# A change to a kernel

A Trainium2 kernel in Tile. Each change is traced through the code before it is run; then its result is given, and at the end why.

## The inputs

From the reference program:

~~~python
D_MODEL = 1024
BATCH = 1
SEQ = 512
DEPTH = 1
CHUNK = 64
Q_BLOCK = 128
PLE_DIM = 256
D_FF = 4 * D_MODEL
EPS = 1e-6
GLA_HEADS = 4
GLA_DK = D_MODEL // 16
GLA_DV = D_MODEL // 8
GLA_GATE_RANK = 16
GLA_TAU = 16.0
GLA_WIDTH = GLA_HEADS * GLA_DV
MLA_HEADS = 8
MLA_NOPE = 64
MLA_ROPE = 32
MLA_V = 64
MLA_QK = MLA_NOPE + MLA_ROPE
MLA_Q_RANK = 256
MLA_KV_RANK = 128
MLA_WIDTH = MLA_HEADS * MLA_V
ROPE_THETA = 10000.0
D_MIX = GLA_WIDTH + MLA_WIDTH
IN_SPLITS = (GLA_HEADS * GLA_DK, GLA_HEADS * GLA_DK, GLA_WIDTH, GLA_GATE_RANK,
             GLA_WIDTH, MLA_Q_RANK, MLA_KV_RANK, MLA_ROPE)
D_IN = (GLA_HEADS * GLA_DK * 2 + GLA_WIDTH * 2 + GLA_GATE_RANK
        + MLA_Q_RANK + MLA_KV_RANK + MLA_ROPE)
DEPTH_2 = 2
N_MIXERS = 2
POOL_WINDOWS = (2, 4, 8, 16)
POOL_GROUPS = len(POOL_WINDOWS)
POOL_GW = D_MODEL // POOL_GROUPS
N_HEADS = 16
HEAD_DIM = D_MODEL // N_HEADS
LEFT_CHUNKS = 8
BAND_CHUNKS = LEFT_CHUNKS + 1
BAND = BAND_CHUNKS * CHUNK
REL_CLIP = 256
def setup_inputs(seed=0):
    out = dict(first_inputs(seed))
    for name, value in second_inputs(seed + 1).items():
        if name != "x":
            out[name + "_2"] = value
    return out
def setup_inputs(seed=0):
    import zlib
    import numpy as np
    out = dict(_drawn_inputs(seed))
    spreads = {}
    factors = {'gla_gate_b': 2.862,
     'mla_q_norm': 5.756,
     'mla_kv_norm': 3.155,
     'qk_norm_q': 5.426,
     'qk_norm_k': 5.377,
     'ple_norm': 4.417,
     'b_ple_gate': 4.48,
     'mix_norm_2': 5.76,
     'ffn_norm_2': 4.712,
     'pool_b_2': 4.63,
     'attn_q_norm_2': 8.0,
     'attn_k_norm_2': 8.0,
     'attn_rel_bias_2': 8.0,
     'ffn_conv_b_2': 6.759}
    for name, (base, spread) in spreads.items():
        noise = np.random.default_rng([zlib.crc32(name.encode()), seed]).standard_normal(out[name].shape)
        drawn = base * np.exp(spread * noise) if base else spread * noise
        out[name] = __import__('jax').numpy.asarray(drawn.astype(out[name].dtype))
    for name, factor in factors.items():
        out[name] = (out[name] * factor).astype(out[name].dtype)
    return out
~~~

## The kernel

This version passes the check below. Parts that the changes do not touch are left out, as marked.

~~~python
from contextlib import ExitStack
import numpy as np
import concourse.bass as bass
import concourse.tile as tile
from concourse import mybir
from concourse._compat import with_exitstack
F32 = mybir.dt.float32
F32R = mybir.dt.float32r
I32 = mybir.dt.int32
AF = mybir.ActivationFunctionType
OP = mybir.AluOpType
AX = mybir.AxisListType
P = 128
T = 512
NT = T // P
DM = 1024
KD = DM // P
FF1 = 4096
FF2 = 2816
EPS = 1e-6
NEG = -1e30
LEVELS = (64, 32, 16, 8, 4, 2, 1)
WINDOWS = (2, 4, 8, 16)
PW = 144
TWO_PI = 6.283185307179586
RC1 = 6.28125
RC2 = 0.00193500518798828125
RC3 = TWO_PI - RC1 - RC2
MAGIC = 12582912.0
def groups(n):
    k = -(-n // 8)
    size = [n // k + (i < n % k) for i in range(k)]
    at, out = 0, []
    for s in size:
        out.append(list(range(at, at + s)))
        at += s
    return out
G1 = groups(FF1 // P)
G2 = groups(FF2 // P)
COLS = {}
ncol = 0
for _name, _n in (
    ("attn_norm", 8), ("mlp_norm", 8), ("ple_norm", 8), ("b_ple", 8), ("mix0", 8), ("mix1", 8), ("ffn0", 8),
    ("ffn1", 8), ("pool_b", 8), ("pool_s", 8), ("q_norm", 2), ("kv_norm", 1), ("mla_gq", 1), ("mla_gk", 1),
    ("att_gq", 1), ("att_gk", 1), ("cw0", 66), ("cw1", 66), ("cb0", 22), ("cb1", 22),
):
    COLS[_name] = ncol
    ncol += _n
class Pace:
    def __init__(self):
        self.free = dict.fromkeys(("tensor", "vector", "scalar", "gpsimd", "sync"), 0.0)
        self.ready, self.open, self.banks, self.table = {}, {}, [0.0] * 8, None
        self.mine, self.step = set(), 0
    def allot(self, tile):
        self.ready[tile.tensor.name] = self.banks.pop(0)
        self.open[tile.tensor.name] = (0, 0.0)
    def give_up(self, n):
        for name in sorted(self.open, key=lambda k: self.open[k][0])[-n:]:
            self.banks.append(self.open.pop(name)[1])
    @staticmethod
    def size(x):
        return int(np.prod(x.shape[1:]))
    def note(self, engine, op, args, kw):
        aps = [x for x in list(args) + list(kw.values()) if hasattr(x, "tensor") and hasattr(x, "free_size")]
        outs = aps[:1] + ([kw["accum_out"]] if kw.get("accum_out") is not None else [])
        ins = aps[1:] + (aps[:1] if op == "copy_predicated" else [])
        n, m = self.size(outs[0]), max([self.size(x) for x in ins], default=0)
        if engine == "tensor":
# ... lines 69 to 72 left out
            else:
                cost = max(0.214, n / 600) * (0.5 if outs[0].shape[0] == 64 else 1)
        elif engine == "vector":
            fast = op in ("tensor_copy", "tensor_scalar") and all(x.space == "SB" or "SB" in str(x.space) for x in aps)
            cost = 0.068 + (m if op == "tensor_reduce" else n) / (1920 if fast else 960)
            if any(n > 1 and x.free_size() == 1 for x in ins):
                cost += 0.063
        elif engine == "scalar":
            cost = 0.09 + n / 1190 + (0.093 if len(outs) > 1 or hasattr(kw.get("scale"), "tensor") else 0)
        elif engine == "gpsimd":
            cost = 0.23 + 0.165 * n if kw.get("op") == OP.pow else 0.1 + n / (350 if ins else 1400)
        else:
            cost = outs[0].shape[0] * n * 4 / 360e3
        if engine == "scalar":
            f = next((str(x) for x in args if isinstance(x, mybir.ActivationFunctionType)), "")
            if any(f.endswith(x) for x in ("Exp", "Ln", "Sin", "Silu", "Sigmoid")) and f != self.table:
                self.table = f
                cost += 1.28
        needs = ins + [x for x in outs if x.tensor.name not in self.mine or engine != "tensor"]
        start = max([self.free[engine]] + [self.ready.get(x.tensor.name, 0.0) for x in needs])
        if engine == "tensor":
# ... lines 94 to 103 left out
    def __init__(self, pace, name, real):
        self.pace, self.name, self.real = pace, name, real
    def __getattr__(self, op):
        call = getattr(self.real, op)
        def issue(*args, **kw):
            self.pace.note(self.name, op, args, kw)
            return call(*args, **kw)
        return issue
class Engines:
    def __init__(self, pace, nc):
        for name in pace.free:
            setattr(self, name, Engine(pace, name, getattr(nc, name)))
class Norm:
    def __init__(self, gain):
        self.gain, self.xs, self.acc, self.count = gain, [None] * KD, None, 0
        self.ms = self.r = self.R = None
    def has(self, k):
        return lambda: self.xs[k] is not None
    def has_r(self):
        return self.r is not None
    def has_row(self):
        return self.R is not None
class Block:
    NS, N3, NSM = 64, 8, 48
    NW, NL = 4, 3
    AHEAD_M, AHEAD_A = (1, 1), (3, 2)
    SLACK = 0.1
    ROOM = 5
    PM, PG = 2, 3
    DEC, SCT = 1, 2
    HELP = 0.0
    def __init__(self, ctx, tc, a):
        self.pace = Pace()
        self.tc, self.nc, self.a = tc, Engines(self.pace, tc.nc), a
        self.sp = ctx.enter_context(tc.tile_pool(name="sp", bufs=1))
        self.pp = ctx.enter_context(tc.tile_pool(name="pp", bufs=1, space=bass.MemoryType.PSUM))
        ctx.enter_context(tc.manual_schedule())
        self.tasks, self.issued = [], 0
        self.units, self.loaded, self.ready_units = [], {}, {}
        self.n_load = self.n_split = self.n_use = self.n_free = 0
        self.banks = 0
        self.done = set()
    def spawn(self, gen, prio):
        self.issued += 1
        self.tasks.append([(prio, self.issued), gen, None])
        self.step(self.tasks[-1])
    def step(self, task):
        try:
            task[2] = next(task[1])
        except StopIteration:
            self.tasks = [u for u in self.tasks if u is not task]
    def drive(self):
        ready = self.pace.ready
        while self.tasks:
            for t in sorted(self.tasks, key=lambda t: t[0]):
                while callable(t[2]) and t[2]() and t in self.tasks:
                    self.step(t)
            able = [(max([ready.get(x.tensor.name, 0.0) for x in t[2]], default=0.0), t) for t in self.tasks
                    if not callable(t[2])]
            if not able:
                if any(callable(t[2]) and t[2]() for t in self.tasks):
                    continue
                assert not self.tasks, "tasks wait for each other"
                return
            now = self.pace.free["tensor"] + self.SLACK
            best = min([(t[0], t) for at, t in able if at <= now], default=None, key=lambda e: e[0])
            self.step(best[1] if best else min(able, key=lambda e: (e[0], e[1][0]))[1])
    def has(self, what):
        return lambda: what in self.done
    def room(self, most=None):
        most = self.ROOM if most is None else most
        return lambda: self.banks <= most
    def slot(self, name, dt=F32, shape=(P, T)):
        return self.sp.tile(list(shape), dt, tag="s2", bufs=self.NS, name=name)
    def slot3(self, name, dt=F32, shape=(P, 768)):
        return self.sp.tile(list(shape), dt, tag="s3", bufs=self.N3, name=name)
    def small(self, name, n, dt=F32):
        return self.sp.tile([P, 16], dt, tag="sm", bufs=self.NSM, name=name)[:, :n]
    def bank(self, name):
        self.banks += 1
        assert self.banks <= 8
        t = self.pp.tile([P, T], F32, tag="ps", bufs=8, name=name)
        self.pace.allot(t)
        return t
    def free(self, n=1):
        self.banks -= n
        self.pace.give_up(n)
    def col(self, name, i=0, rows=slice(0, P)):
        c = COLS[name] + i
        return self.cols[rows, c:c + 1]
    def load_units(self, most=None):
        while self.n_load < min(self.n_split + self.NL, len(self.units)) and (most is None or self.n_load < most):
            src, cols = self.units[self.n_load]
            t = self.sp.tile([P, 1024], F32, tag="ws", bufs=self.NL, name="ws")
            self.nc.sync.dma_start(t[:, :cols], src)
            self.loaded[self.n_load] = t
            self.n_load += 1
    def split_unit(self):
        self.load_units()
        nc, n = self.nc, self.n_split
        cols = self.units[n][1]
        t = self.loaded.pop(n)
        h = self.sp.tile([P, 1024], F32R, tag="wh", bufs=self.NW, name="wh")
        l = self.sp.tile([P, 1024], F32R, tag="wl", bufs=self.NW, name="wl")
# ... lines 208 to 211 left out
        for cs in (slice(0, cols // 2), slice(cols // 2, cols)):
            nc.scalar.activation(h[:, cs], t[:, cs], AF.Copy)
            self.sub(l[:, cs], t[:, cs], h[:, cs].bitcast(F32))
        self.ready_units[n] = h, l
        self.load_units()
    def splitter(self):
        while self.n_split < len(self.units):
            yield lambda: self.n_split - self.n_free < self.NW
            self.load_units()
            yield [self.loaded[self.n_split]] + ([self.freed_by[self.n_split - self.NW]] if self.n_split >= self.NW else [])
            self.split_unit()
    def unit(self, *shape):
        n = self.n_use
        self.n_use += 1
        yield lambda: n in self.ready_units
        cols = self.units[n][1]
        assert cols == shape[0] * shape[1], (cols, shape)
        self.got = tuple(t[:, :cols].rearrange("p (k n) -> p k n", k=shape[0]) for t in self.ready_units.pop(n))
    def used(self, ps):
        self.freed_by.append(ps)
        self.freed.append(self.pace.ready[ps.tensor.name])
        self.n_free += 1
    def sub(self, out, a, b):
        p = self.pace
        n = p.size(out)
        at = max(p.ready.get(x.tensor.name, 0.0) for x in (out, a, b))
        late = [max(p.free[e], at) + n * c for e, c in (("vector", 1 / 960), ("gpsimd", 1 / 420))]
        (self.nc.gpsimd if late[1] + self.HELP < late[0] else self.nc.vector).tensor_sub(out, a, b)
    def mm3(self, out, a, b, start, stop):
        mm = self.nc.tensor.matmul
        mm(out, a[0], b[0], start=start, stop=False, skip_group_check=True)
        mm(out, a[0], b[1], start=False, stop=False, skip_group_check=True)
        mm(out, a[1], b[0], start=False, stop=stop, skip_group_check=True)
    def hilo(self, name, src, scale=None, rows=P, cols=T):
        nc = self.nc
        h, l = self.slot(name + "h", F32R), self.slot(name + "l", F32R)
        hh, ll = h[:rows, :cols], l[:rows, :cols]
        if scale is None:
            nc.scalar.activation(hh, src, AF.Copy)
            nc.vector.tensor_sub(ll, src, hh.bitcast(F32))
        else:
            nc.scalar.activation(hh, src, AF.Copy, scale=scale)
            nc.vector.scalar_tensor_tensor(ll, src, scale, hh.bitcast(F32), op0=OP.mult, op1=OP.subtract)
        return h, l
    def power(self, name, src, n):
        out = self.small(name, n)
        self.nc.gpsimd.tensor_tensor(out, src, self.mhalf[:, :n], op=OP.pow)
        return out
    def fm(self, ps, unit, acts, at=0, n=None):
        n = n or unit[0].shape[1]
        for k in range(n):
            yield lambda: acts[k] is not None
            yield [*unit, *acts[k]]
            self.mm3(ps, (unit[0][:, at + k], unit[1][:, at + k]), acts[k], k == 0, k == n - 1)
    def tm(self, xs, out):
        for u in range(2):
            yield from self.unit(4, 256)
            unit = self.got
            for k in range(4):
                yield lambda: xs[4 * u + k] is not None
                x = xs[4 * u + k]
                for j in range(NT):
                    if j % 2 == 0:
                        yield [*unit, *x]
                    self.mm3(out[j // 2][:, (j % 2) * 256:(j % 2 + 1) * 256],
                             (x[0][:, j * P:(j + 1) * P], x[1][:, j * P:(j + 1) * P]), (unit[0][:, k], unit[1][:, k]),
                             u + k == 0 and j % 2 == 0, u == 1 and k == 3)
            self.used(out[1])
    def prep(self, norm, d, x, row=True):
        yield [x]
        norm.xs[d] = self.hilo("xs", x, scale=self.col(norm.gain, d))
        self.square(norm, x, row)
    def square(self, norm, x, row=True, late=True):
        nc = self.nc
        sq = self.slot("sq")
        nc.scalar.activation(sq, x, AF.Square)
        if norm.acc is None:
            norm.acc = sq
        else:
            (nc.vector if late and norm.count > 5 else nc.gpsimd).tensor_add(norm.acc, norm.acc, sq)
        norm.count += 1
        if norm.count == KD:
            self.spawn(self.stats(norm, row), 1)
    def stats(self, norm, row):
# ... lines 296 to 298 left out
        ps = self.bank("pst")
# ... lines 300 to 302 left out
        norm.acc = None
        norm.ms = self.small("ms", NT)
        nc.vector.tensor_scalar(norm.ms, ps[:, :NT], 1.0 / DM, EPS, op0=OP.mult, op1=OP.add)
        self.free()
        norm.r = self.power("r", norm.ms, NT)
        if not row:
            return
        yield [norm.r]
        dg = self.slot("dg")
        for j in range(NT):
            nc.vector.tensor_scalar(dg[:, j * P:(j + 1) * P], self.ident, norm.r[:, j:j + 1], None, op0=OP.mult)
        yield self.room(7)
        yield [dg]
        ps = self.bank("psr")
        nc.tensor.matmul(ps, self.ones, dg, start=True, stop=True)
        R = self.slot("R")
        nc.scalar.activation(R, ps, AF.Copy)
        self.free()
        norm.R = R
    def add_to(self, m, ps, after):
        yield [ps]
        self.nc.vector.tensor_add(self.x[m], self.x[m], ps)
        self.free()
        after(m)
    def units_mix(self):
        a = self.a
        u = [(a["w_ckv"][0], 1024), (a["w_cq"][0], 1024), (a["w_cq"][1], 1024), (a["w_misc"][0], 512)]
        u += [(a["w_gqk"][i], 1024) for i in range(4)]
        u += [(a["w_gv"][i], 1024) for i in range(4)] + [(a["w_gr"][i], 1024) for i in range(4)]
        u += [(a["w_out"][i], 1024) for i in range(8)]
        return u
    def mix_start(self, norm):
        nc, a = self.nc, self.a
        xin = []
        def load(d):
            t = self.slot("xin")
            nc.sync.dma_start(t, a["xT"][d])
            xin.append(t)
        def split(d):
            norm.xs[d] = self.hilo("xs", xin[d], scale=self.col(norm.gain, d))
        load(0)
        load(1)
        self.load_units(1)
        for d in range(2, KD):
            load(d)
        self.load_units(2)
        nc.sync.dma_start(self.ident, a["c_ident"])
        self.load_units(3)
        split(0)
        split(1)
        self.split_unit()
        for d in range(2, KD):
            split(d)
        self.split_unit()
        for d in range(KD):
            self.square(norm, xin[d], late=False)
        self.split_unit()
        self.wu_in = []
        for src, n in [(a["w_ukv"][0][:, i * 512:(i + 1) * 512], 512) for i in range(2)] + [
                (a["w_uq"][g][:, k * 384:(k + 1) * 384], 384) for g in range(2) for k in range(2)]:
            t = self.slot("wu")
            nc.sync.dma_start(t[:, :n], src)
            self.wu_in.append((t, n))
        self.gla_m = [self.slot(f"gm{i}", F32R) for i in range(3)]
        tmp = []
        for i, n in enumerate((512, 384, 256)):
            t = self.slot("gmf")
            nc.sync.dma_start(t[:, :n], a["c_decay"][:, 512 * i:512 * i + n] if i < 2 else a["c_decay"][:, 896:1152])
            tmp.append((i, n, t))
        self.mask = self.slot("mask", I32)
        nc.sync.dma_start(self.mask[:, :448], a["c_mask"])
        self.rows = self.slot("rows")
        nc.sync.dma_start(self.rows[:, :192], a["g_rows"].partition_broadcast(P))
        self.w2 = self.rows[:, 192:448]
        nc.sync.dma_start(self.w2[32:49], a["gate_w2"])
        pi, inv = self.small("pi", NT, I32), self.small("inv", 16)
        nc.sync.dma_start(pi, a["pos"])
        nc.sync.dma_start(inv, a["c_freq"].partition_broadcast(P))
        def later():
            yield lambda: norm.count == KD
            yield [t for _, _, t in tmp] + [self.rows, pi, inv]
            for i, n, t in tmp:
                nc.vector.tensor_copy(self.gla_m[i][:, :n], t[:, :n])
            self.gkc = self.small("gkc", 1)
            nc.vector.tensor_mul(self.gkc[:96], self.col("mla_gq", rows=slice(0, 96)),
                                 self.col("mla_gk", rows=slice(0, 96)))
            yield from self.rope_tables(pi, inv)
        return later()
    def rope_tables(self, pi, inv):
        nc, v = self.nc, self.nc.vector
        pf = self.small("pf", NT)
        v.tensor_copy(pf, pi)
# ... lines 395 to 409 left out
        self.rope = {}
        for i, key in enumerate("qk"):
            t = self.slot("rope" + key)
            for m, src in enumerate((c, s)):
                dst = t[:, m * 128:(m + 1) * 128].rearrange("p (j h i) -> p j h i", j=NT, h=2)
                g = self.rows[:, 128 + 32 * i:160 + 32 * i].rearrange("p (h i) -> p h i", h=2)
# ... lines 416 to 420 left out
    def latent(self, i, ps, norm):
        nc, v, s = self.nc, self.nc.vector, self.nc.scalar
        yield [ps]
        if i < 3:
# ... lines 425 to 427 left out
        else:
            t = self.slot("misc")
            s.activation(t[:48], ps[:48], AF.Copy)
            yield norm.has_row
            yield [t, norm.R]
# ... lines 433 to 437 left out
    def lat_stats(self, norm):
        nc, v = self.nc, self.nc.vector
        ps = self.bank("pls")
        for g, tiles in enumerate((self.lat[:1], self.lat[1:])):
            for j in range(NT):
                for i, t in enumerate(tiles):
                    nc.tensor.matmul(ps[:, g * NT + j:g * NT + j + 1], t[2][:, j * P:(j + 1) * P], self.ones[:, :1],
                                     start=i == 0, stop=i == len(tiles) - 1, skip_group_check=True)
        ex = self.small("ex", NT)
        v.tensor_scalar(ex, norm.ms, EPS, None, op0=OP.mult)
# ... lines 448 to 456 left out
    def mla_weights(self):
        out = []
        for t, n in self.wu_in:
            yield [t]
            h, l = self.hilo("wu", t[:, :n], cols=n)
            out.append((h[:, :n], l[:, :n]))
        self.wu, self.wu_in = out, None
    def rotate(self, out, src, tab, j, n):
        v = self.nc.vector
        C, S = (t[:, j] if j is not None else t for t in tab)
# ... lines 467 to 469 left out
        if j is not None:
            C = C[:, None, :].to_broadcast([P, n, 32])
            S = S[:, None, :].to_broadcast([P, n, 32])
# ... lines 473 to 480 left out
        yield [t[2] for t in self.lat]
# ... lines 482 to 484 left out
        ps = self.bank("pkr")
# ... lines 486 to 646 left out
        def finish():
            yield lambda: count[1] == NT
            yield [ob]
            self.att[pr] = self.hilo("om", ob)
            self.free()
# ... lines 652 to 659 left out
        def finish(i, ps):
            yield norm.has_row
            yield [ps, norm.R]
            t = self.slot("gqk")
            if i < 2:
                v.scalar_tensor_tensor(t, ps, 0.125, norm.R, op0=OP.mult, op1=OP.mult)
            else:
                v.tensor_mul(t, ps, norm.R)
            self.free()
            (self.gq if i < 2 else self.gk)[i % 2] = t
# ... lines 670 to 698 left out
    def gla(self):
# ... lines 700 to 823 left out
        def finish(j, po):
            js = slice(j * P, (j + 1) * P)
            yield self.has("g")
            yield [po]
            sq = self.slot("osq")
            s.activation(sq, po, AF.Square)
            yield [sq]
            ss = self.small("oss", 4)
            v.tensor_reduce(ss, sq.rearrange("p (h i) -> p h i", h=4), axis=AX.X, op=OP.add)
            v.tensor_scalar(ss, ss, 1.0 / 128, EPS, op0=OP.mult, op1=OP.add)
            ro = self.power("ro", ss, 4)
            yield [ro]
            on = self.slot("on")
            for hd in range(4):
                hs = slice(hd * P, (hd + 1) * P)
                v.scalar_tensor_tensor(on[:, hs], po[:, hs], ro[:, hd:hd + 1], self.gg[j][:, hs], op0=OP.mult, op1=OP.mult)
            yield self.room(7)
            yield [on]
            if self.og is None:
                self.og = [(self.slot("ogh", F32R), self.slot("ogl", F32R)) for h in range(4)]
            ps = self.bank("pot")
            for hd in range(4):
                nc.tensor.transpose(ps[:, hd * P:(hd + 1) * P], on[:, hd * P:(hd + 1) * P], self.ident)
            for hd in range(4):
                s.activation(self.og[hd][0][:, js], ps[:, hd * P:(hd + 1) * P], AF.Copy)
            for hd in range(4):
                v.tensor_sub(self.og[hd][1][:, js], ps[:, hd * P:(hd + 1) * P], self.og[hd][0][:, js].bitcast(F32))
            self.free()
            out.append(j)
            if len(out) == NT:
                self.done.add("gla")
        self.og = None
# ... lines 856 to 859 left out
        for j in range(NT):
            yield lambda: j in sct
            got = dec.pop(j)
            if j + 1 < NT:
# ... lines 864 to 868 left out
                kd = self.slot("kd")
                s.activation(kd[:, :256], ps[:, :256], AF.Copy)
                self.free()
            yield self.room(7)
            yield [sct[j]] + ([state] if j else [])
            po = self.bank("po")
            for hd in range(4):
                hs = slice(hd * P, (hd + 1) * P)
                nc.tensor.matmul(po[:, hs], sct[j][:, hs], self.vg[j][:, hs], start=hd == 0, stop=False, skip_group_check=True)
                if j and hd % 2:
                    fs = slice((hd - 1) * P, (hd + 1) * P)
                    nc.tensor.matmul(po[:, fs], got[hd // 2][2][:, :P], state[:, fs], start=False, stop=True,
                                     skip_group_check=True)
            del sct[j]
            ou = self.slot("ou")
            s.activation(ou, po, AF.Copy)
            self.free()
            self.spawn(finish(j, ou), self.PG)
            if j + 1 < NT:
# ... lines 888 to 905 left out
                state = new
    def part_out(self, acts, after=lambda m: None):
        n = len(acts)
        for u in range(n):
            yield from self.unit(8, 128)
            unit = self.got
            for i in range(8 // n):
                yield self.room()
                ps = self.bank("pw")
                yield from self.fm(ps, unit, acts, i * n, n)
                if i == 8 // n - 1:
                    self.used(ps)
                self.spawn(self.add_to(8 // n * u + i, ps, after), 0)
    def load_x(self, name):
        tiles = [self.slot(name) for d in range(KD)]
        for d in range(KD):
            self.nc.sync.dma_start(tiles[d], self.a["xT"][d])
        return tiles
    def mix(self, norm, after):
        self.att = [None] * 4
        self.lat, self.kr_raw, self.gl, self.wu = [None] * 3, None, None, None
        self.gq, self.gk = [None] * 2, [None] * 2
        later = self.mix_start(norm)
        self.spawn(self.splitter(), 0)
        self.spawn(later, 4)
        self.spawn(self.mla_weights(), 5)
        self.spawn(self.mla(norm), self.PM)
        self.spawn(self.gla(), self.PG)
        for i in range(4):
            n = 128 if i < 3 else 64
            yield from self.unit(8, n)
            unit = self.got
            yield self.room()
            ps = self.bank("pl")
            yield from self.fm(ps if i < 3 else ps[:64], unit, norm.xs)
            self.used(ps)
            self.spawn(self.latent(i, ps, norm), 0)
        yield from self.gla_inputs(norm)
        yield norm.has_r
        yield from self.gla_values(norm)
        norm.xs = unit = None
        self.x = self.load_x("x")
        yield lambda: None not in self.att[:2]
        yield from self.part_out(self.att[:2])
        yield self.has("gla")
        yield from self.part_out(self.og)
        yield lambda: None not in self.att
        yield from self.part_out(self.att[2:], after)
        self.att = self.og = self.gg = self.vg = self.gq = self.gk = None
    def units_mlp(self):
        a = self.a
        ups = [[(a["w_up"][i], 1024) for i in g] for g in G1]
        downs = [[(a["w_down"][gi * 8 + m], len(g) * 128) for m in range(KD)] for gi, g in enumerate(G1)]
        return self.weave(ups, downs)
    @staticmethod
    def weave(ups, downs):
        out = list(ups[0])
        for i in range(1, len(ups)):
            out += ups[i] + downs[i - 1]
        return out + downs[-1]
    def down(self, acts, after):
        for m in range(KD):
            yield from self.unit(len(acts), 128)
            unit = self.got
            yield self.room()
            ps = self.bank("pdn")
            yield from self.fm(ps, unit, acts)
            self.used(ps)
            self.spawn(self.add_to(m, ps, after), 0)
    def product(self, norm, name, finish):
        yield from self.unit(8, 128)
        unit = self.got
        yield self.room()
        ps = self.bank(name)
        yield from self.fm(ps, unit, norm.xs)
        self.used(ps)
        self.spawn(finish(ps), 0)
    def mlp(self, norm, after):
        v, s = self.nc.vector, self.nc.scalar
        def finish(acts, i, ps):
            yield norm.has_row
            yield [ps, norm.R]
            t = self.slot3("ht")[:, :T]
            v.scalar_tensor_tensor(t, ps, 0.0, norm.R, op0=OP.max, op1=OP.mult)
            self.free()
            yield [t]
            s.activation(t, t, AF.Square)
            acts[i] = self.hilo("h", t)
        pend = None
        for gi, g in enumerate(G1):
            acts = [None] * len(g)
            for i in range(len(g)):
                yield from self.product(norm, "pup", lambda ps, acts=acts, i=i: finish(acts, i, ps))
            if gi == len(G1) - 1:
                norm.xs = None
                self.spawn(self.load_p(), 5)
            if pend is not None:
                yield from self.down(pend, lambda m: None)
            pend = acts
        yield from self.down(pend, after)
    def units_ple(self):
        a = self.a
        u = [(a["w_proj"][0], 1024), (a["w_proj"][1], 1024)]
        return u + [(a["w_gate1"][i], 1024) for i in range(8)]
    def load_p(self):
        self.ph = [None] * 2
        for d in range(2):
            t = self.slot("pin")
            self.nc.sync.dma_start(t, self.a["pT"][d])
            yield [t]
            self.ph[d] = self.hilo("ph", t)
    def ple(self, norm, after):
        v, s = self.nc.vector, self.nc.scalar
        proj = [None] * KD
        def keep(m, ps):
            yield [ps]
            proj[m] = self.slot("proj")
            s.activation(proj[m], ps, AF.Copy)
            self.free()
        for u in range(2):
            yield from self.unit(8, 128)
            unit = self.got
            for m in range(4):
                yield self.room()
                ps = self.bank("ppj")
                yield from self.fm(ps, unit, self.ph, 2 * m, 2)
                if m == 3:
                    self.used(ps)
                self.spawn(keep(4 * u + m, ps), 0)
        self.ph = None
        def finish(m, ps):
            yield norm.has_row
            yield [ps, norm.R]
            t = self.slot3("gt")[:, :T]
            v.tensor_mul(t, ps, norm.R)
            self.free()
            yield [t]
            s.activation(t, t, AF.Sigmoid, bias=self.col("b_ple", m))
            yield [t]
            v.tensor_mul(t, t, proj[m])
            v.tensor_add(self.x[m], self.x[m], t)
            proj[m] = None
            after(m)
        for m in range(KD):
            yield from self.product(norm, "pgt", lambda ps, m=m: finish(m, ps))
        norm.xs = None
    def units_pool(self):
        return [(self.a["w_pool"][i], 1024) for i in range(2)]
    def pool(self, norm, after):
        nc, v, s = self.nc, self.nc.vector, self.nc.scalar
        pm = []
        for i in range(3):
            t = self.slot("pm")
            pm.append(t)
            nc.sync.dma_start(t[:, :3 * PW], self.a["c_pool"][i])
        def pmat(g, first):
            c = 2 * g + (1 if first else 0)
            return pm[c // 3][:, (c % 3) * PW:(c % 3 + 1) * PW]
# ... lines 1064 to 1068 left out
        def keep(g, b, ps):
            yield [ps]
            for c in range(2):
                s.activation(us[2 * b + c][g // 2][:, (g % 2) * 256:(g % 2 + 1) * 256], ps[:, c * 256:(c + 1) * 256], AF.Copy)
            self.free()
            kept[0] += 1
# ... lines 1075 to 1092 left out
        norm.xs = None
        yield lambda: kept[0] == 8 and norm.has_r()
        yield [norm.r]
        for i in range(2):
            for j in range(NT):
                v.tensor_scalar(us[j][i], us[j][i], norm.r[:, j:j + 1], None, op0=OP.mult)
        def finish(m, ps):
            yield [ps]
            t = self.slot3("pt")[:, :T]
            s.activation(t, ps, AF.Identity, scale=self.col("pool_s", m), bias=sb[:, m:m + 1])
            self.free()
            yield [t]
            v.tensor_add(self.x[m], self.x[m], t)
            after(m)
        for m in range(KD):
            yield self.room()
            yield [us[j][m // 4] for j in range(NT)] + pm
# ... lines 1110 to 1115 left out
    def units_ffn(self, L):
        a = self.a
        ups = [sum(([(a[f"w_fg{L}"][i], 1024), (a[f"w_fv{L}"][i], 1024)] for i in g), []) for g in G2]
        downs = [[(a[f"w_fo{L}_{gi}"][m], len(g) * 128) for m in range(KD)] for gi, g in enumerate(G2)]
        return self.weave(ups, downs)
    def ffn(self, L, norm, after):
        v, s = self.nc.vector, self.nc.scalar
        cw = [lambda i, t=t: self.col(f"cw{L}", t * 22 + i) for t in range(3)]
        def gate(i, ps, got):
# ... lines 1125 to 1137 left out
        def value(ps, got, acts, i):
            yield norm.has_row
            yield [ps, norm.R]
            t = self.slot("fv")
            v.tensor_mul(t, ps, norm.R)
            self.free()
            yield lambda: got
            yield [t, *got]
            v.tensor_mul(t, t, got[0])
            acts[i] = self.hilo("y", t)
        pend = None
        for gi, g in enumerate(G2):
            acts = [None] * len(g)
            for n, i in enumerate(g):
                got = []
                yield from self.product(norm, "pf", lambda ps, i=i, got=got: gate(i, ps, got))
                yield from self.product(norm, "pf", lambda ps, n=n, got=got, acts=acts: value(ps, got, acts, n))
            if gi == len(G2) - 1:
                norm.xs = None
            if pend is not None:
                yield from self.down(pend, lambda m: None)
            pend = acts
        yield from self.down(pend, after)
    def units_att(self):
        a = self.a
        u = []
        for g in range(4):
            for w in ("w_v", "w_q", "w_k"):
                u += [(a[w][2 * g + i], 1024) for i in range(2)]
        return u + [(a["w_o"][i], 1024) for i in range(8)]
    def attention(self, norm, after):
        nc, v, s = self.nc, self.nc.vector, self.nc.scalar
        self.att, self.qk, self.va, self.heads, self.free_heads = [None] * 8, {}, {}, {}, 2
        gc = self.small("agc", 1)
        v.scalar_tensor_tensor(gc, self.col("att_gq"), 8.0, self.col("att_gk"), op0=OP.mult, op1=OP.mult)
        ex = []
        def heads():
            for pr in range(8):
                g = pr // 2
                yield lambda: all((g, w, b) in self.qk for w in range(2) for b in range(2)) and self.free_heads > 0
                self.free_heads -= 1
                tiles = []
# ... lines 1180 to 1189 left out
        def norms(g, w, b, ps):
# ... lines 1191 to 1193 left out
            if w == 0:
                s.activation(t, ps, AF.Copy)
                self.free()
            yield lambda: ex
# ... lines 1198 to 1209 left out
        def keep(g, b, ps):
            yield norm.has_r
            if not ex:
                ex.append(self.small("aex", NT))
                v.tensor_scalar(ex[0], norm.ms, 64.0 * EPS, None, op0=OP.mult)
            yield [ps, norm.r]
            t = self.slot("aqkv")
            for c in range(2):
                cs = slice(c * 256, (c + 1) * 256)
                s.activation(t[:, cs], ps[:, cs], AF.Copy, scale=norm.r[:, 2 * b + c:2 * b + c + 1])
            self.free()
            self.va[g, b] = t
        def pairs():
            def load(pr):
                tiles = []
                for h in range(2):
                    tiles.append(self.slot("bias"))
                    nc.sync.dma_start(tiles[h], self.a["rel"][2 * pr + h])
                return tiles
            ahead = load(0)
            for pr in range(8):
                bias, ahead = ahead, load(pr + 1) if pr < 7 else None
                yield bias
                for e in bias:
                    nc.gpsimd.memset(e[:64, T - 64:], NEG)
                yield lambda: pr in self.heads and (pr // 2, 0) in self.va and (pr // 2, 1) in self.va
                yield from self.attend(
                    pr, lambda k, h, pr=pr: self.va[pr // 2, k // 2][:, (k % 2) * 256 + (pr % 2 * 2 + h) * 64:][:, :64],
                    lambda t, pr=pr: self.qk[pr // 2, 0, t // 2][1][:, (t % 2) * 4 + pr % 2 * 2:][:, :2], bias, "a", *self.AHEAD_A)
        self.spawn(heads(), 2)
        self.spawn(pairs(), 2)
        for g in range(4):
            for w in (2, 0, 1):
                yield self.room(self.ROOM - 1)
                pss = [self.bank("paq") for b in range(2)]
                yield from self.tm(norm.xs, pss)
                for b in range(2):
                    self.spawn(keep(g, b, pss[b]) if w == 2 else norms(g, w, b, pss[b]), 0)
        norm.xs = None
        yield lambda: None not in self.att[:4]
        yield from self.part_out(self.att[:4])
        yield lambda: None not in self.att[:6]
        yield from self.part_out(self.att[4:6])
        yield lambda: None not in self.att
        yield from self.part_out(self.att[6:], after)
        self.att = self.va = self.qk = None
    STAGES = ("mix", "mlp", "ple", "pool", "ffn0", "att", "ffn1")
    GAIN = dict(mix="attn_norm", mlp="mlp_norm", ple="ple_norm", pool="mix0", ffn0="ffn0", att="mix1", ffn1="ffn1")
    def everything(self, stages):
        nc, a = self.nc, self.a
        units = dict(mix=self.units_mix, mlp=self.units_mlp, ple=self.units_ple, pool=self.units_pool,
                     ffn0=lambda: self.units_ffn(0), att=self.units_att, ffn1=lambda: self.units_ffn(1))
        for st in stages:
            self.units += units[st]()
        self.freed, self.freed_by = [], []
        self.cols = self.sp.tile([P, ncol], F32, tag="cols", name="cols")
        nc.sync.dma_start(self.cols, a["cols"])
        self.ident = self.sp.tile([P, P], F32, tag="ident", name="ident")
        self.ones = self.sp.tile([P, P], F32, tag="ones", name="ones")
        nc.vector.memset(self.ones, 1.0)
        self.halves = self.sp.tile([P, 2], F32, tag="halves", name="halves")
        nc.vector.memset(self.halves, 0.0)
        for c in range(2):
            nc.vector.memset(self.halves[c * 64:(c + 1) * 64, c:c + 1], 1.0)
        self.mhalf = self.sp.tile([P, 8], F32, tag="mhalf", name="mhalf")
        nc.vector.memset(self.mhalf, -0.5)
        warm = self.small("warm", 1)
        nc.scalar.activation(warm, self.ones[:, :1], AF.Copy)
        self.spawn(self.main(stages), 9)
        self.drive()
    def main(self, stages):
        run = dict(mix=self.mix, mlp=self.mlp, ple=self.ple, pool=self.pool, att=self.attention,
                   ffn0=lambda *x: self.ffn(0, *x), ffn1=lambda *x: self.ffn(1, *x))
        rows = dict(pool=False, att=False)
        norm = Norm(self.GAIN[stages[0]])
        if stages[0] != "mix":
            self.nc.sync.dma_start(self.ident, self.a["c_ident"])
            self.x = self.load_x("x")
            self.spawn(self.splitter(), 0)
            for d in range(KD):
                self.spawn(self.prep(norm, d, self.x[d], rows.get(stages[0], True)), 0)
            if stages[0] == "ple":
                self.spawn(self.load_p(), 0)
        for i, st in enumerate(stages):
            if i + 1 < len(stages):
                nxt = Norm(self.GAIN[stages[i + 1]])
                row = rows.get(stages[i + 1], True)
                def after(m, nxt=nxt, row=row):
                    self.spawn(self.prep(nxt, m, self.x[m], row), 0)
            else:
                nxt = None
                def after(m):
                    self.nc.sync.dma_start(self.a["out"][m], self.x[m])
            yield from run[st](norm, after)
            norm = nxt
@with_exitstack
def block_kernel(ctx: ExitStack, tc: tile.TileContext, arrays, stages=Block.STAGES):
    Block(ctx, tc, arrays).everything(stages)
def pack_fm(w, kts):
    k, m = w.shape
    t = w.reshape(k // P, P, m // P, P)[kts]
    return np.ascontiguousarray(t.transpose(2, 1, 0, 3)).reshape(m // P, P, len(kts) * P)
def pack_tm(w, n=512, ks=2):
    k, m = w.shape
    t = w.reshape(k // (ks * P), ks, P, m // n, n)
    return np.ascontiguousarray(t.transpose(3, 0, 2, 1, 4)).reshape(-1, P, ks * n)
def pack_parts(w, parts):
    out = []
    for kts in parts:
        t, n = pack_fm(w, kts), 8 // len(kts)
        out.append(t.reshape(-1, n, P, len(kts) * P).transpose(0, 2, 1, 3).reshape(-1, P, 8 * P))
    return np.ascontiguousarray(np.concatenate(out))
def decay_matrix():
    j, i = np.arange(P)[:, None], np.arange(P)[None, :]
    out = []
    for h in LEVELS:
        m = (i // (2 * h)) * 2 * h + h - 1
        right = (i // h) % 2 == 1
        out.append(np.where(right, (j > m) & (j <= i), (j > i) & (j <= m)))
    out += [j <= i, j > i]
    return np.concatenate(out, 1).astype(np.float32)
def level_mask():
    s = np.arange(P)[:, None]
    out = []
    for h in LEVELS:
        t = np.arange(P).reshape(-1, 2, h)[:, 1, :].reshape(1, -1)
        out.append((s // (2 * h) == t // (2 * h)) & ((s // h) % 2 == 0))
    return np.concatenate(out, 1).astype(np.int32)
def pool_matrices():
    s, t = np.arange(P)[:, None], np.arange(PW)[None, :]
    out = np.zeros((9, P, PW), np.float32)
    for g, w in enumerate(WINDOWS):
        for first in range(2):
            cnt = np.minimum(t + 1, w) if first else np.full_like(t, w)
            m = np.where((s <= t) & (s > t - w), np.float32(1) / cnt.astype(np.float32), np.float32(0))
            out[2 * g + first] = m - (s == t)
    return np.ascontiguousarray(out.reshape(3, 3, P, PW).transpose(0, 2, 1, 3)).reshape(3, P, 3 * PW)
def columns(v):
    return v.reshape(-1, P).T
def lay_out(x, p, positions, attn_norm, w_in, gla_gate_w2, gla_gate_b, gla_out_norm, mla_q_norm, mla_w_uq, mla_kv_norm,
            mla_w_ukv, qk_norm_q, qk_norm_k, w_out, mlp_norm, w_mlp_up, w_mlp_down, ple_norm, w_ple_gate, b_ple_gate,
            w_ple_proj, mix_norm_2, ffn_norm_2, pool_w_2, pool_b_2, pool_scale_2, attn_wqkv_2, attn_q_norm_2,
            attn_k_norm_2, attn_rel_bias_2, attn_wo_2, ffn_w_gate_2, ffn_w_val_2, ffn_conv_w_2, ffn_conv_b_2, ffn_w_out_2):
    o = {}
    f = np.float32
    o["xT"] = np.ascontiguousarray(x[0].T).reshape(KD, P, T)
    o["pT"] = np.ascontiguousarray(p[0, 0].T).reshape(2, P, T)
    o["pos"] = np.ascontiguousarray(positions[0].reshape(NT, P).T)
    w = w_in[0]
    gq, gk, gv, gl, gr, cq, ckv, kr = np.split(w, np.cumsum([256, 256, 512, 16, 512, 256, 128]), axis=1)
    all8 = list(range(8))
    o["w_ckv"], o["w_cq"] = pack_fm(ckv, all8), pack_fm(cq, all8)
    misc = np.concatenate([kr, gl, np.zeros((DM, 16), f)], 1)
    o["w_misc"] = np.ascontiguousarray(misc.reshape(8, P, 64).transpose(1, 0, 2)).reshape(1, P, 512)
    o["w_gqk"] = np.concatenate([pack_fm(gq, all8), pack_fm(gk, all8)])
    o["w_gv"], o["w_gr"] = pack_tm(gv, 256, 4), pack_tm(gr, 256, 4)
    ukv = mla_w_ukv[0].reshape(P, 8, 2, 64).transpose(0, 2, 1, 3)
    o["w_ukv"] = np.ascontiguousarray(ukv).reshape(1, P, 1024)
    o["w_uq"] = np.ascontiguousarray(mla_w_uq[0].reshape(2, P, 2, 384).transpose(2, 1, 0, 3)).reshape(2, P, 768)
    o["gate_w2"] = np.concatenate([gla_gate_w2[0], gla_gate_b[0][None]], 0)
    o["g_rows"] = np.concatenate([gla_out_norm[0], qk_norm_q[0, 64:], qk_norm_k[0, 64:]])
    o["c_freq"] = (f(10000.0) ** (-np.arange(0, 32, 2, dtype=f) / f(32))).astype(f)
    o["w_out"] = pack_parts(w_out[0], [[4, 5], [0, 1, 2, 3], [6, 7]])
    o["w_up"] = pack_fm(w_mlp_up[0], all8)
    o["w_down"] = np.concatenate([pack_fm(w_mlp_down[0], g) for g in G1])
    o["w_gate1"] = pack_fm(w_ple_gate[0], all8)
    proj = pack_fm(w_ple_proj[0], [0, 1])
    o["w_proj"] = np.ascontiguousarray(proj.reshape(2, 4, P, 256).transpose(0, 2, 1, 3)).reshape(2, P, 1024)
    o["w_pool"] = np.ascontiguousarray(pool_w_2[0].reshape(2, 2, 2, P, 256).transpose(0, 3, 1, 2, 4)).reshape(2, P, 1024)
    for L in range(2):
        o[f"w_fg{L}"], o[f"w_fv{L}"] = pack_fm(ffn_w_gate_2[L], all8), pack_fm(ffn_w_val_2[L], all8)
        for gi, g in enumerate(G2):
            o[f"w_fo{L}_{gi}"] = pack_fm(ffn_w_out_2[L], g)
    q, k, v = np.split(attn_wqkv_2[0], 3, axis=1)
    o["w_q"], o["w_k"], o["w_v"] = pack_tm(q, 256, 4), pack_tm(k, 256, 4), pack_tm(v, 256, 4)
    o["w_o"] = pack_parts(attn_wo_2[0], [[0, 1, 2, 3], [4, 5], [6, 7]])
    rel = np.clip(np.arange(P)[:, None] - np.arange(T)[None, :] + 384, -256, 256) + 256
    o["rel"] = np.ascontiguousarray(attn_rel_bias_2[0][:, rel])
    cols = np.zeros((P, ncol), f)
    c96 = np.zeros((2, P), f)
    c96[:, 64:] = 1
    c96[0, :64], c96[1, :64] = qk_norm_q[0, :64], qk_norm_k[0, :64]
    for name, val in (
        ("attn_norm", attn_norm[0]), ("mlp_norm", mlp_norm[0]), ("ple_norm", ple_norm[0]), ("b_ple", b_ple_gate[0]),
        ("mix0", mix_norm_2[0]), ("mix1", mix_norm_2[1]), ("ffn0", ffn_norm_2[0]), ("ffn1", ffn_norm_2[1]),
        ("pool_b", pool_b_2[0]), ("pool_s", pool_scale_2[0]), ("q_norm", mla_q_norm[0]), ("kv_norm", mla_kv_norm[0]),
        ("mla_gq", c96[0]), ("mla_gk", c96[1]), ("att_gq", np.tile(attn_q_norm_2[0], 2)),
        ("att_gk", np.tile(attn_k_norm_2[0], 2)), ("cw0", ffn_conv_w_2[0].reshape(-1)), ("cw1", ffn_conv_w_2[1].reshape(-1)),
        ("cb0", ffn_conv_b_2[0]), ("cb1", ffn_conv_b_2[1]),
# ... lines 1399 to 1407 left out
def kernel(**inputs):
# ... lines 1409 to 1413 left out
    for name, a in laid.items():
        arrays[f"in_{name}"] = a
        aps[name] = nc.dram_tensor(f"in_{name}", a.shape, mybir.dt.from_np(a.dtype), kind="ExternalInput").ap()
    aps["out"] = nc.dram_tensor("out_0_dram", (KD, P, T), F32, kind="ExternalOutput").ap()
# ... lines 1418 to 1423 left out
~~~

## The check

Each version is built for the chip and then run in the instruction-level simulator with its race detector on. The run must end, and the outputs must be finite and agree with the reference within bounds. A version can fail by a data race, a semaphore race, a deadlock, NaN or inf, wrong values, a read of memory that it has not written, or a refusal by the build. The simulator fills memory that was never written with NaN and refuses most reads of bytes that still belong to an earlier tile. Tile gives a tile its slot at its first write; tiles of one tag take their slots in the order in which the code first writes them, while other ready work may be reordered; a deadlock over slots is found when the kernel is built. The race detector takes semaphore waits and drains, with what follows from them, as order. Queue order serves between TensorE's matmuls and transposes, except in the row-tile case below; on another engine it does not order a compute instruction's write after an earlier compute instruction's read, whatever the distance. It also counts as data races, when nothing orders them, two engines on one PSUM bank and 32-partition quadrant, reads included; two matmuls from different row tiles of one tiling mode into one bank and quadrant; and two Pool instructions in which different Q7 cores both read or both write the same 16 partitions, the cores being counted from each operand's start partition. A wait on an engine's compute instruction covers its earlier compute instructions. Most reads of SBUF or PSUM bytes last written under another tensor's name are refused, padding included.

## Change 1, to the kernel above

~~~diff
--- before.py
+++ after.py
@@ -27,16 +27,16 @@
 RC2 = 0.00193500518798828125
 RC3 = TWO_PI - RC1 - RC2
 MAGIC = 12582912.0
-def groups(n):
-    k = -(-n // 8)
+def groups(n, most):
+    k = -(-n // most)
     size = [n // k + (i < n % k) for i in range(k)]
     at, out = 0, []
     for s in size:
         out.append(list(range(at, at + s)))
         at += s
     return out
-G1 = groups(FF1 // P)
-G2 = groups(FF2 // P)
+G1 = groups(FF1 // P, 6)
+G2 = groups(FF2 // P, 8)
 COLS = {}
 ncol = 0
 for _name, _n in (
@@ -329,8 +329,8 @@
         u = [(a["w_ckv"][0], 1024), (a["w_cq"][0], 1024), (a["w_cq"][1], 1024), (a["w_misc"][0], 512)]
         u += [(a["w_gqk"][i], 1024) for i in range(4)]
         u += [(a["w_gv"][i], 1024) for i in range(4)] + [(a["w_gr"][i], 1024) for i in range(4)]
-        u += [(a["w_out"][i], 1024) for i in range(8)]
-        return u
+        out = [(a["w_out"][i], 1024) for i in range(8)]
+        return u + out[:2] + (self.units_project() if self.early else []) + out[2:]
     def mix_start(self, norm):
         nc, a = self.nc, self.a
         xin = []
@@ -947,6 +947,8 @@
         self.x = self.load_x("x")
         yield lambda: None not in self.att[:2]
         yield from self.part_out(self.att[:2])
+        if self.early:
+            yield from self.project()
         yield self.has("gla")
         yield from self.part_out(self.og)
         yield lambda: None not in self.att
@@ -955,7 +957,7 @@
     def units_mlp(self):
         a = self.a
         ups = [[(a["w_up"][i], 1024) for i in g] for g in G1]
-        downs = [[(a["w_down"][gi * 8 + m], len(g) * 128) for m in range(KD)] for gi, g in enumerate(G1)]
+        downs = [[(a[f"w_down{gi}"][m], len(g) * 128) for m in range(KD)] for gi, g in enumerate(G1)]
         return self.weave(ups, downs)
     @staticmethod
     def weave(ups, downs):
@@ -998,15 +1000,15 @@
                 yield from self.product(norm, "pup", lambda ps, acts=acts, i=i: finish(acts, i, ps))
             if gi == len(G1) - 1:
                 norm.xs = None
-                self.spawn(self.load_p(), 5)
             if pend is not None:
                 yield from self.down(pend, lambda m: None)
             pend = acts
         yield from self.down(pend, after)
     def units_ple(self):
         a = self.a
-        u = [(a["w_proj"][0], 1024), (a["w_proj"][1], 1024)]
-        return u + [(a["w_gate1"][i], 1024) for i in range(8)]
+        return [(a["w_gate1"][i], 1024) for i in range(8)]
+    def units_project(self):
+        return [(self.a["w_proj"][i], 1024) for i in range(2)]
     def load_p(self):
         self.ph = [None] * 2
         for d in range(2):
@@ -1014,13 +1016,13 @@
             self.nc.sync.dma_start(t, self.a["pT"][d])
             yield [t]
             self.ph[d] = self.hilo("ph", t)
-    def ple(self, norm, after):
-        v, s = self.nc.vector, self.nc.scalar
+    def project(self):
+        self.spawn(self.load_p(), 5)
         proj = [None] * KD
         def keep(m, ps):
             yield [ps]
             proj[m] = self.slot("proj")
-            s.activation(proj[m], ps, AF.Copy)
+            self.nc.scalar.activation(proj[m], ps, AF.Copy)
             self.free()
         for u in range(2):
             yield from self.unit(8, 128)
@@ -1032,7 +1034,10 @@
                 if m == 3:
                     self.used(ps)
                 self.spawn(keep(4 * u + m, ps), 0)
-        self.ph = None
+        self.ph, self.proj = None, proj
+    def ple(self, norm, after):
+        v, s = self.nc.vector, self.nc.scalar
+        proj, self.proj = self.proj, None
         def finish(m, ps):
             yield norm.has_row
             yield [ps, norm.R]
@@ -1259,6 +1264,9 @@
         nc, a = self.nc, self.a
         units = dict(mix=self.units_mix, mlp=self.units_mlp, ple=self.units_ple, pool=self.units_pool,
                      ffn0=lambda: self.units_ffn(0), att=self.units_att, ffn1=lambda: self.units_ffn(1))
+        self.early = "mix" in stages and "ple" in stages
+        if "ple" in stages and not self.early:
+            self.units += self.units_project()
         for st in stages:
             self.units += units[st]()
         self.freed, self.freed_by = [], []
@@ -1288,8 +1296,8 @@
             self.spawn(self.splitter(), 0)
             for d in range(KD):
                 self.spawn(self.prep(norm, d, self.x[d], rows.get(stages[0], True)), 0)
-            if stages[0] == "ple":
-                self.spawn(self.load_p(), 0)
+        if "ple" in stages and not self.early:
+            yield from self.project()
         for i, st in enumerate(stages):
             if i + 1 < len(stages):
                 nxt = Norm(self.GAIN[stages[i + 1]])
@@ -1371,7 +1379,8 @@
     o["c_freq"] = (f(10000.0) ** (-np.arange(0, 32, 2, dtype=f) / f(32))).astype(f)
     o["w_out"] = pack_parts(w_out[0], [[4, 5], [0, 1, 2, 3], [6, 7]])
     o["w_up"] = pack_fm(w_mlp_up[0], all8)
-    o["w_down"] = np.concatenate([pack_fm(w_mlp_down[0], g) for g in G1])
+    for gi, g in enumerate(G1):
+        o[f"w_down{gi}"] = pack_fm(w_mlp_down[0], g)
     o["w_gate1"] = pack_fm(w_ple_gate[0], all8)
     proj = pack_fm(w_ple_proj[0], [0, 1])
     o["w_proj"] = np.ascontiguousarray(proj.reshape(2, 4, P, 256).transpose(0, 2, 1, 3)).reshape(2, P, 1024)
~~~

### Trace

1. Hunks, in order.
 - `groups(n, most)`: `G1` is now split by 6, `G2` by 8.
 - `units_mix`: two `w_proj` units go between `w_out` units 2 and 3 (tags ws, wh, wl).
 - `mix`: `project()` runs after the first `part_out`.
 - `units_mlp`: reads `w_down{gi}`[m].
 - `mlp`: `load_p` is no longer spawned there.
 - `units_ple`: loses the projection units, which move to `units_project`.
 - `project`: spawns `load_p`, makes 8 `proj` tiles (tag s2) through "ppj" banks, and sets `self.proj`.
 - `ple`: takes `self.proj`.
 - `everything` and `main`: the `early` flag and the path without mix.
 - `lay_out`: one `w_down{gi}` array per group.

2. Group arithmetic. `groups(32, 6)`: k = 6 and 32 % 6 = 2, so the sizes are 6,6,5,5,5,5. They sum to 32 and the lists run 0..5, 6..11, 12..16, 17..21, 22..26, 27..31. `groups(22, 8)`: k = 3, sizes 8,7,7, the same as before. `pack_fm(w_mlp_down[0], g)` gives (8, 128, 128·len), that is 768 or 640 columns. `units_mlp` states `len(g) * 128`, and `down` asks for `unit(len(acts), 128)`, so `assert cols == shape[0] * shape[1]` holds: 768 = 6·128 and 640 = 5·128. The halves in `split_unit` are 384 and 320 columns, whole numbers inside the 1024-wide tiles. Lines 208 to 211 of it are not printed.

3. Does the weave agree with use? `weave` emits ups[0], ups[1], downs[0], ups[2], downs[1], and so on to ups[5], downs[4], downs[5]. `mlp` runs up 0, up 1, down 0, up 2, down 1, and at the end down 5 after the loop. The sequences match for six groups as they did for four. Each down group sums different k tiles into `self.x[m]`, so all 32 hidden tiles are added once, and `after` is passed only with the last.

4. Unit order in mix. `pack_parts` with [4,5] makes n = 4 and two units; [0,1,2,3] makes four; [6,7] makes two. Thus `out[:2]` is exactly the part that `part_out(self.att[:2])` uses (n = 2, u = 0,1). Next come `w_proj[0]` and `w_proj[1]`, and `project` calls `unit(8, 128)` twice. `out[2:]` then serves `part_out(self.og)` and `part_out(self.att[2:], after)`. A shift by one unit would multiply by wrong weights with no assertion, since every size is 1024; the counts rule this out.

5. Are units returned? `project` calls `self.used(ps)` at m == 3 of each unit, so `n_free` advances by one per unit. At the second unit the splitter condition `n_split - n_free < 4` can still be met. `freed_by` gets one entry per unit, so `freed_by[n_split - NW]` exists whenever the condition is true.

6. Is `self.ph` there for the first `fm`? `spawn` steps the task at once, so `self.ph = [None] * 2` runs before `project` continues. `fm` receives that list and waits on `acts[k] is not None`. `load_p` has priority 5, above main's 9, and waits only for `pin`. By the last product (m = 3 of u = 1) both entries have been filled and `load_p` has written its last, so the assignment of None to `self.ph` cannot hit a later `self.ph[d] =`.

7. Does `ple` meet a `proj[m]` of None? `keep` has priority 0, copies the bank, and frees it. The list object is handed over, so late `keep` tasks still fill it. The six groups of mlp work lie between, each needing banks with `self.banks <= 5`, and a `keep` is ready as soon as its own bank is. The first gate `finish` needs a norm built from final x. `proj[m]` is written by then, and no other name covers the bytes. `AF.Copy` from PSUM to SBUF and `tensor_mul` on SBUF are unchanged operations.

8. PSUM. The project bank is taken after `yield self.room()`, so at most six are held after it, and `room(7)` users can still proceed. Each "ppj" bank holds one group of six matmuls (two k, three each): the first has start true, the last stop true. Live tiles never share a bank, so no other engine meets that group. `keep` reads after the group by the tracked dependency; the Trainium skill asks for bank-wise guarding, and the tracked tile gives it.

9. The `early` flag. It is set before `units[st]()` is called, so `units_mix` finds it. With all stages it is true, and the extra units of the other path are not added. In `main` the guarded `project()` is then skipped. On a run without mix, `units_project()` comes first in the list and `project()` is the first consumer, with the splitter spawned; this agrees too.

10. Slots of tag s2, 64 in all. In mlp before: x 8, xs 16, R 1, two groups of acts 2·8·2 = 32, total 57. Now: 8 + 16 + 1 + 2·6·2 = 24 and proj 8, total 57 again. The smaller group pays exactly for the 8 held tiles. In the last group the old `pin` and `ph` tiles are gone, so that point is lighter. In ple the proj tiles were already live beside x, xs and the next xs, so nothing is added there.

11. The same question in mix. After `load_x`, xs (16) has been dropped and x (8) taken. `project` then adds proj 8, ph 4 and up to 2 pin, while the printed holders may include og 8, gg 4, vg 4, att 8, gla_m 3, mask, rows and rope 2. That sums to 8 + 14 + 24 + 7 = 53, and what gla and the last mla pairs work with comes on top. ph is given up before `part_out(self.og)`. Those working tiles sit in `gla`, `mla` and `attend`, which are partly left out, so the peak cannot be formed.

12. End of mix: x 8, proj 8, next xs up to 16, two squares, att 8, og 8, gg 4, vg 4 make 58, with up to 7 constants and still others, such as gq and gk 4, if every reference still counts as a holder. That count is an upper one: the last accessors of gg, vg and much of att are past by then, and whether a held name keeps the slot is not shown. Since the peak of step 11 cannot be formed, whether the tightest point is here or at the projection stays open. Either stays an open possibility for a slot deadlock, not a shown fault.

13. DMA order. The `pin` loads are on the sync queue between x loads and later weights. They read DRAM inputs nobody writes. The waits for slots are on tiles whose readers were issued earlier, so a stall there does not by itself close a cycle.

14. Weighing. Unit order, indices, shapes, bank counts and handover all close. The riskiest new access is the write of `proj[m]` in `keep`, eight slots held from mix through mlp; in mlp it is closed by `G1 = groups(FF1 // P, 6)`, which restores 57. The remaining danger is a deadlock over s2 slots in mix, resting on lines not printed. The forecast is a pass, with that deadlock as the main alternative.

Verdict before the run: it passes the check (chance of passing: 69 in 100).

### Result

The version passed the check.

## Why change 1 passed

A near version deadlocked:

~~~text
DeadlockException: Deadlock detected!
Tile ws_4007 (needed by I-4008, InstDMACopy from kernel.py::110) is waiting for a slot of tag 'ws' (without tag= or offset=, a tile's tag is its name) of pool 'sp' (bufs=3); all of that tag's slots are held by ws_3887, ws_3927, ws_3967.
[cut]
~~~

From that version to this one:

~~~diff
--- before.py
+++ after.py
@@ -28,6 +28,6 @@
 RC3 = TWO_PI - RC1 - RC2
 MAGIC = 12582912.0
-def groups(n):
-    k = -(-n // 8)
+def groups(n, most):
+    k = -(-n // most)
     size = [n // k + (i < n % k) for i in range(k)]
     at, out = 0, []
@@ -36,6 +36,6 @@
         at += s
     return out
-G1 = groups(FF1 // P)
-G2 = groups(FF2 // P)
+G1 = groups(FF1 // P, 6)
+G2 = groups(FF2 // P, 8)
 COLS = {}
 ncol = 0
@@ -958,5 +958,5 @@
         a = self.a
         ups = [[(a["w_up"][i], 1024) for i in g] for g in G1]
-        downs = [[(a["w_down"][gi * 8 + m], len(g) * 128) for m in range(KD)] for gi, g in enumerate(G1)]
+        downs = [[(a[f"w_down{gi}"][m], len(g) * 128) for m in range(KD)] for gi, g in enumerate(G1)]
         return self.weave(ups, downs)
     @staticmethod
@@ -1380,5 +1380,6 @@
     o["w_out"] = pack_parts(w_out[0], [[4, 5], [0, 1, 2, 3], [6, 7]])
     o["w_up"] = pack_fm(w_mlp_up[0], all8)
-    o["w_down"] = np.concatenate([pack_fm(w_mlp_down[0], g) for g in G1])
+    for gi, g in enumerate(G1):
+        o[f"w_down{gi}"] = pack_fm(w_mlp_down[0], g)
     o["w_gate1"] = pack_fm(w_ple_gate[0], all8)
     proj = pack_fm(w_ple_proj[0], [0, 1])
~~~

The place most likely to break is tag "s2", `NS` = 64, in `mlp`. `project` now runs in `mix`, so its eight `proj` tiles stay live until `ple` reads them, through the whole of `mlp`. There `down(pend, ...)` begins after the next group's ups, so two groups of `acts` live at once. The sum is x 8, xs 16, R 1, proj 8, plus two groups at two tiles (high, low) for each index.

With `G1 = groups(FF1 // P, 6)` the largest groups have 6: 33 + 24 = 57. With the near version's `groups(n)` they have 8: 33 + 32 = 65, one more than the tag has. The passing kernel also had groups of 8, but no `proj` tile was live in `mlp`: 57.

The near run stopped with `ws_4007` waiting while `ws_3887`, `ws_3927` and `ws_3967` hold all three slots. That tag is likely only the far end of the cycle: no slot for the 65th tile, the last low one, so the weight splits issued behind its write wait, the down products that would release the earlier group's tiles cannot finish, and the loaded units stay unsplit. The visible message does not name "s2"; the differing lines and the count do.

The rule, that a tile waits until a slot of its tag is free and that a cycle fails the build, comes from the check's text and the message.

On a chip. No chip run of this version is shown, and a pass in the simulator leaves that open.

The trace in hindsight. The forecast was right. Step 10 decided it: 57 slots before, and 8 + 16 + 1 + 24 + 8 = 57 after, out of 64. It named the true protecting line, though it did not work out the 65 that groups of 8 would give. Steps 11 and 12 rested on left-out lines of `gla`, `mla` and `attend`; the doubt there, a deadlock over "s2" slots in `mix`, is settled by the run, since the build found none. The upper count of step 12, 58 plus 7 and others, would exceed 64 if every reference held its slot, so not all of them do at once.

To carry over. When a change moves the making of tiles ahead of another stage, add them to that stage's peak in the same tag, with both overlapping groups at their largest size, and compare with `bufs`. The tag that a deadlock message names may only be where the stall ends up.
